# A change to a kernel

A Trainium2 kernel in raw Bass. Each change is traced through the code before it is run; then its result is given, and at the end why.

## The inputs

From the reference program:

~~~python
D_MODEL = 1024
BATCH = 1
SEQ = 256
DEPTH = 2
GRID_W = 64
ROPE_THETA = 10000.0
Q_BLOCK = 128
EPS = 1e-6
PLE_DIM = 256
MLA_HEADS = 8
MLA_Q_LORA = 256
MLA_KV_LORA = 128
MLA_NOPE = 64
MLA_ROPE = 32
MLA_V = 64
GLA_HEADS = 4
GLA_DK = 64
GLA_DV = 128
GLA_GATE_RANK = 16
GLA_GATE_NORM = 16.0
GLA_CHUNK = 64
GQA_HEADS = 16
GQA_KV_HEADS = 4
GQA_HEAD_DIM = 64
N_EXPERTS = 16
EC_CAPACITY_FACTOR = 2
EXPERT_FF = 1024
D_MIX = MLA_HEADS * MLA_V + GLA_HEADS * GLA_DV
EVEN_SPLITS = (MLA_Q_LORA, MLA_KV_LORA, MLA_ROPE,
               GLA_HEADS * GLA_DK, GLA_HEADS * GLA_DK, GLA_HEADS * GLA_DV,
               2 * GLA_GATE_RANK, GLA_HEADS * GLA_DV)
ODD_SPLITS = (GQA_HEADS * GQA_HEAD_DIM, GQA_KV_HEADS * GQA_HEAD_DIM, GQA_KV_HEADS * GQA_HEAD_DIM)
N_EVEN = (DEPTH + 1) // 2
N_ODD = DEPTH // 2
DEEPNORM_ALPHA = (2.0 * DEPTH) ** 0.25
DEEPNORM_BETA = (8.0 * DEPTH) ** -0.25
HEAD_DIM = 64
RET_HEADS = (3 * D_MODEL // 8) // HEAD_DIM
RET_CHUNK = 256
MOBA_TOPK = 3
def setup_inputs(seed=0):
    out = dict(first_inputs(seed))
    for name, value in second_inputs(seed + 1).items():
        if name != "x":
            out[name + "_2"] = value
    return out
def setup_inputs(seed=0):
    import zlib
    import numpy as np
    out = dict(_drawn_inputs(seed))
    spreads = {}
    factors = {'mla_q_norm': 8.0,
     'mla_kv_norm': 8.0,
     'gla_gate_w_fwd': 3.378,
     'gla_gate_b_fwd': 6.922,
     'gla_gate_w_bwd': 3.218,
     'gla_gate_b_bwd': 6.989,
     'gla_norm': 8.0,
     'gqa_q_norm': 8.0,
     'gqa_k_norm': 8.0,
     'ple_gate_b': 8.0,
     'ffn1_norm_2': 3.975,
     'conv_b_2': 2.946,
     'conv_ln_g_2': 28.35,
     'conv_ln_b_2': 26.001,
     'ffn2_norm_2': 5.069,
     'final_norm_2': 7.46,
     'mix_norm_2': 3.729}
    for name, (base, spread) in spreads.items():
        noise = np.random.default_rng([zlib.crc32(name.encode()), seed]).standard_normal(out[name].shape)
        drawn = base * np.exp(spread * noise) if base else spread * noise
        out[name] = __import__('jax').numpy.asarray(drawn.astype(out[name].dtype))
    for name, factor in factors.items():
        out[name] = (out[name] * factor).astype(out[name].dtype)
    return out
~~~

## The kernel

This version passes the check below. Parts that the changes do not touch are left out, as marked.

~~~python
import concourse.bass as bass
import concourse.mybir as mybir
import numpy as np
from concourse.alu_op_type import AluOpType as ALU
F32 = mybir.dt.float32
BF16 = mybir.dt.bfloat16
I32 = mybir.dt.int32
F32R = mybir.dt.float32r
ACT = mybir.ActivationFunctionType
AX = mybir.AxisListType.X
P = 128
SEQ = 256
TILES = SEQ // P
D = 1024
DC = D // P
# ... lines 16 to 37 left out
EXPERTS, FF, PLE_DIM = 16, 1024, 256
CAP = 2 * SEQ // EXPERTS
QUADS = 4
QW = FF // QUADS
# ... lines 42 to 46 left out
F_GROUPS = D_FF // FG
# ... lines 48 to 79 left out
class Signal:
    def __init__(self, nc, name):
        self.sem = nc.alloc_semaphore(name)
        self.base = 0
    def at(self, n):
        return self.base + n
    def advance(self, n):
        self.base += n
class Chain:
    def __init__(self, nc, name):
        self.sem = nc.alloc_semaphore(name)
# ... lines 91 to 95 left out
class WeightStream:
    def __init__(self, nc, ring):
        self.ring = ring
        self.arrived = [nc.alloc_semaphore(f"weights_arrived_{s}") for s in range(WEIGHT_SLOTS)]
        self.used = nc.alloc_semaphore("weights_used")
# ... lines 101 to 103 left out
    def add(self, loads, index, n_loads=1):
# ... lines 105 to 116 left out
    def issue(self, sp):
        for u in range(self.issued, min(self.taken + WEIGHT_SLOTS, len(self.units))):
            if u >= WEIGHT_SLOTS:
                sp.wait_ge(self.used, u - WEIGHT_SLOTS + 1)
# ... lines 121 to 126 left out
def plan_weights(nc, stream, t):
    def matrix(w, n, leading=0):
        widths = [min(BANK, n - n0) for n0 in range(0, n, BANK)]
        for i, width in enumerate(widths):
# ... lines 131 to 135 left out
            stream.add(loads, n0)
# ... lines 137 to 143 left out
    def experts(layer):
# ... lines 145 to 156 left out
        for e in range(EXPERTS):
            for part in parts:
                stream.add(part, e)
    def ffn(which, layer):
        wg, wu, wd = (t[f"ffn{which}_{k}_2"] for k in ("wg", "wu", "wd"))
        def up(slot, f0):
            halves = slot.rearrange("p (h c f) -> p h c f", h=2, c=DC)
            return [(halves[:, h], w[layer, :, bass.ds(f0, FG)].rearrange("(c p) f -> p c f", p=P))
                    for h, w in enumerate((wg, wu))]
# ... lines 166 to 168 left out
        for i in range(F_GROUPS):
            stream.add(up, i * FG, 2)
            stream.add(down, i * FG)
    for layer in range(DEPTH):
        if layer % 2 == 0:
            matrix(t["w_in_even"][0], EVEN_IN)
            stream.add(up_projections, 0, 2)
# ... lines 176 to 179 left out
        stream.add(ple_projection, layer)
        experts(layer)
    for layer in range(DEPTH):
        ffn(1, layer)
        matrix(t["w_in_2"][layer], IN_2, 2 * CONV_W)
        matrix(t["w_out_2"][layer], D)
        ffn(2, layer)
def build_program(nc, t, out):
    address = {}
    def sb(name, *dims, dtype=F32):
        made = nc.alloc_sbuf_tensor(name, [P, *dims], dtype)
        address[name] = nc.sbuf_base - int(np.prod(dims)) * (2 if dtype == BF16 else 4)
        return made
    ring = sb("weight_ring", WEIGHT_SLOTS, SLOT)
# ... lines 194 to 199 stand in the diff
    rope_mla = sb("rope_mla", TILES, 2, ROPE_A // 2)
    rope_gqa = sb("rope_gqa", TILES, 2, HD // 2)
    causal, group_mean = chunk_masks[:, 0, :], chunk_masks[:, 1, :]
    zeros_bf = sb("zeros_bf", BANK, dtype=BF16)
    half_power = sb("half_power", 32)
    norm_cols = sb("norm_cols", DC)
    routers = sb("routers", DEPTH, DC, EXPERTS)
    stat = sb("stat", 128)
    arena_size = 18552
    arena = sb("arena", arena_size)
    def over(name, below, word, *dims):
        return nc.alloc_sbuf_tensor_at(name, [P, *dims], F32R, offset=address[below] + 4 * word)
    HALF = DC // 2 * BANK
    PARTS_AT, GATE_LOW_AT = (arena_size - 4 * HALF) // 8 * 8, (arena_size - DC * SEQ) // 8 * 8
    x_hi, x_lo = over("x_hi", "x_cols", 0, DC, SEQ), over("x_lo", "mix_cols", 0, DC, SEQ)
    gate_parts = over("gate_hi", "mix_cols", 0, DC, SEQ), over("gate_lo", "arena", GATE_LOW_AT, DC, SEQ)
    mix_lo = over("mix_lo", "arena", 4096, DC, SEQ)
    w_parts, gate_w_parts = (tuple(over(f"{name}_{part}", "arena", at + i * 2 * HALF, 2, HALF)
                                   for i, part in enumerate(("hi", "lo")))
                             for name, at in (("w", PARTS_AT), ("gate_w", 0)))
    ONE_HOT_AT, REST_AT, ROUTER_AT, SQUARES_AT = 12544, 8192, 15712, 14336
    rows_hi, rows_lo = over("rows_hi", "x_cols", 0, TILES, D), over("rows_lo", "arena", REST_AT, TILES, D)
# ... lines 222 to 227 stand in the diff
    ps = nc.alloc_psum_tensor("psum", [P, 8, BANK], F32)
    signals = {}
    def signal(name):
        if name not in signals:
            signals[name] = Signal(nc, name)
        return signals[name]
    dve_chain, act_chain, pool_chain = (Chain(nc, n) for n in ("dve_chain", "act_chain", "pool_chain"))
    stream = WeightStream(nc, ring)
    plan_weights(nc, stream, t)
    params = signal("params_loaded")
    setup_loaded = signal("setup_loaded")
    routers_loaded = signal("routers_loaded")
    params_count = [0]
    class Arena:
        def __init__(self, at=0):
            self.at = at
        def take(self, *dims):
            n = int(np.prod(dims))
            assert self.at + n <= arena_size, (self.at, n)
# ... lines 247 to 284 left out
    def column_steps(src, high, low, gain=None, root_diag=None, roots_ready=None, rows_ready=None):
# ... lines 286 to 288 left out
        def turn(pe):
            setup_ready(pe)
            if roots_ready is not None:
# ... lines 292 to 299 left out
            for a in range(TILES):
                if rows_ready is not None:
# ... lines 302 to 306 left out
        def keep_high(act):
            if gain is not None:
                act.wait_ge(gains_loaded.sem, gains_loaded.at(16))
            for b in range(DC // 2):
                act.wait_ge(turned.sem, turned.at(b + 1))
                if gain is None:
# ... lines 313 to 318 left out
        def keep_low(dve):
            for b in range(DC // 2):
# ... lines 321 to 323 left out
                if gain is None:
# ... lines 325 to 332 left out
    def close_columns():
        signal("columns_turned").advance(DC // 2), signal("columns_high_kept").advance(DC // 2)
        columns_made.advance(DC // 2)
    def columns_ready(engine, banks=DC // 2):
        engine.wait_ge(columns_made.sem, columns_made.at(banks - DC // 2))
    def to_columns(block, src, high, low, first_high, load, first_low=None, rows_ready=None, cast_first=False):
# ... lines 339 to 353 left out
        def _(dve):
            keep_low(dve)
            if first_low is not None:
                first_low(dve)
        close_columns()
    class PartedProducts:
        def __init__(self, first, n, x_high, x_low, banks, parts=w_parts, freed=None,
                     x_made=None):
            self.first, self.n, self.x_high, self.x_low, self.banks, self.freed = first, n, x_high, x_low, banks, freed
# ... lines 363 to 369 left out
        def raw(self, i, half):
            n = DC // 2 * self.width(i)
            return stream.slot(self.first + i)[:, half * n:(half + 1) * n]
        def part_high(self, act, i, half):
            k = 2 * i + half
            if half == 0:
                stream.wait(act, self.first + i)
# ... lines 377 to 380 left out
        def part_low(self, dve, i, half):
            src = self.raw(i, half)
            dve.wait_ge(self.high.sem, self.high.at(2 * i + half + 1))
            dve.tensor_tensor(self.w_lo[:, half, 0:src.shape[-1]], src, self.w_hi[:, half, 0:src.shape[-1]].bitcast(F32),
                              ALU.subtract).then_inc(self.low.sem if half == 0 else stream.used, 1)
        def first_high(self, act):
            self.part_high(act, 0, 0), self.part_high(act, 0, 1)
        def products(self, pe, i, only=None):
            width = self.width(i)
            for half in (range(2) if only is None else (only,)):
                high, low = (w[:, half, 0:DC // 2 * width].rearrange("p (c n) -> p c n", c=DC // 2) for w in
                             (self.w_hi, self.w_lo))
                for w_part, x_parts in ((high, (self.x_high, self.x_low)), (low, (self.x_high,))):
                    if w_part is high:
                        pe.wait_ge(self.high.sem, self.high.at(2 * i + half + 1))
                        if i == 0 and self.x_made is not None:
                            pe.wait_ge(self.x_made.sem, self.x_made.at(half + 1))
                        elif i == 0:
                            columns_ready(pe, DC // 4 * (half + 1))
                    elif half == 0:
                        pe.wait_ge(self.low.sem, self.low.at(i + 1))
                    else:
                        pe.wait_ge(stream.used, self.first + i + 1)
                    for a in range(TILES):
                        k = TILES * i + a
                        if self.freed is not None and half == 0 and w_part is high and k >= len(self.banks):
                            pe.wait_ge(self.freed.sem, self.freed.at(k - len(self.banks) + 1))
                        for c in range(DC // 2):
                            cc = half * DC // 2 + c
                            for x_part in x_parts:
                                last = pe.matmul(ps[:, self.banks[k % len(self.banks)], 0:width],
                                                 x_part[:, cc, a * P:(a + 1) * P], w_part[:, c, :],
                                                 start=cc == 0 and w_part is high and x_part is self.x_high,
                                                 stop=cc == DC - 1 and w_part is low)
# ... lines 415 to 417 left out
        def close(self):
            self.high.advance(2 * self.units), self.low.advance(self.units), self.done.advance(2 * self.units)
    def projection(n, banks=(4, 5, 6, 7, 0, 1, 2, 3)):
        return PartedProducts(stream.taken, n, x_hi, x_lo, banks, freed=signal("projection_kept"))
    def project(block, job, dst, leading=0, extra=None, activated=None, more_loads=None):
# ... lines 423 to 427 left out
        def _(sp):
            stream.issue(sp)
            if more_loads is not None:
# ... lines 431 to 437 left out
        def _(act):
            def keep(i):
                job.wait(act, i)
                n0 = i * BANK - leading if i * BANK >= leading else n - leading + i * BANK
                for a in range(TILES):
                    bank = ps[:, banks[(TILES * i + a) % len(banks)], 0:job.width(i)]
                    split, function = activated.get(n0, (0, None))
                    if function is None:
# ... lines 446 to 467 left out
        freed.advance(units * TILES)
    def inverse_root(pool, dst, sums, count):
        n = dst.shape[-1]
        pool_chain.link(pool, pool.tensor_scalar(dst, sums, 1.0 / count, EPS, ALU.mult, ALU.add))
        return pool.tensor_tensor(dst, dst, half_power[:, 0:n], ALU.pow)
    def rotate(engine, first, second, cos, sin, scratch, chain=dve_chain):
        fs, sc, fc, ss = scratch
        engine.tensor_tensor(fc, first, cos, ALU.mult)
        engine.tensor_tensor(ss, second, sin, ALU.mult)
        engine.tensor_tensor(fs, first, sin, ALU.mult)
        chain.link(engine, engine.tensor_tensor(sc, second, cos, ALU.mult))
        engine.tensor_tensor(first, fc, ss, ALU.subtract)
        return engine.tensor_tensor(second, fs, sc, ALU.add)
    def norm_stats(dve, y, stats, h, a):
        return dve.bn_stats(stats[:, a, 6 * h:6 * h + 6], y[:, a, h * BANK:(h + 1) * BANK])
    def layer_norm_steps(dve, y, stats, wanted, got, centred):
# ... lines 484 to 490 left out
        for a in range(TILES):
# ... lines 492 to 494 left out
            dve.tensor_tensor(x[:, a, :], y[:, a, :], ln_params[:, 1, :], ALU.add).then_inc(x_written.sem, 1)
    def tile_ready(engine, a):
        engine.wait_ge(x_written.sem, x_written.at(a + 1 - TILES))
    def layer_norm_root(pool, stats, wanted, got):
        pool.wait_ge(wanted.sem, wanted.at(1))
        root = stats[:, :, 14:15]
        pool_chain.link(pool, pool.tensor_scalar(root, stats[:, :, 13:14], 1.0, EPS, ALU.mult, ALU.add))
# ... lines 502 to 509 left out
    def mix_products(job):
# ... lines 511 to 513 left out
        def dve_side(dve):
            for k in range(4):
                if k < 2:
                    chunks = slice(4 * k, 4 * k + 4)
                    dve_chain.link(dve, dve.tensor_copy(x_hi[:, chunks, :], mix_cols[:, chunks, :]))
                    dve.tensor_tensor(mix_lo[:, chunks, :], mix_cols[:, chunks, :], x_hi[:, chunks, :].bitcast(F32),
# ... lines 520 to 522 left out
    def mix_out_norm(block):
        wanted, got, centred = (signal(s) for s in ("root_wanted", "root_ready", "tile_centred"))
        job = PartedProducts(stream.take(2), D, x_hi, mix_lo, range(4), x_made=signal("mix_parts_made"))
# ... lines 526 to 541 left out
        def _(dve):
            dve_side(dve)
            params_ready(dve)
            for h in range(2):
                job.wait(dve, h)
                cols = slice(h * BANK, (h + 1) * BANK)
                for a in range(TILES):
                    last = dve.scalar_tensor_tensor(out=y[:, a, cols], in0=x[:, a, cols], scalar=ALPHA,
                                                    in1=ps[:, 2 * h + a, :], op0=ALU.mult, op1=ALU.add)
# ... lines 551 to 559 left out
        job.x_made.advance(2), wanted.advance(1), got.advance(1), centred.advance(1)
        x_written.advance(TILES)
        return gate_job
    def attention(heads, q_of, k_of, v_of, mix_head, scale, masked, mem, beside=None):
# ... lines 564 to 575 left out
        with nc.Block() as block:
# ... lines 577 to 618 left out
            def _(dve):
                def peaks(h):
                    dve.wait_ge(scores.sem, scores.at(h + 1))
                    src = ps[:, h % deep, :].rearrange("p (a k) -> p a k", a=TILES)
                    if masked:
# ... lines 624 to 626 left out
                        for a in range(TILES):
                            last = dve.tensor_tensor(e_buf[:, h % deep, a, a * P:(a + 1) * P],
                                                     src[:, a, a * P:(a + 1) * P], causal, ALU.add)
                        dve_chain.link(dve, last)
                        for a in range(TILES):
                            last = dve.tensor_reduce(small[:, h % deep, a, 0:1], e_buf[:, h % deep, a, 0:keys(a)], AX,
# ... lines 633 to 653 left out
            def _(act):
# ... lines 655 to 674 left out
                def store(h):
                    act.wait_ge(summed.sem, summed.at(h + 1))
                    act.copy(mix_cols[:, (mix_head + h) // 2, :], ps[:, 6 + h // 2 % 2, 0:SEQ]).then_inc(stored.sem, 1)
# ... lines 678 to 706 left out
    def latent_attention(h):
# ... lines 708 to 733 left out
        with nc.Block() as block:
# ... lines 735 to 744 left out
            def _(act):
# ... lines 746 to 768 left out
                for a in range(TILES):
                    if a == 0:
                        act.wait_ge(ready.sem, ready.at(1))
                    else:
                        act.wait_ge(stream.used, unit + 1)
# ... lines 774 to 794 left out
            def _(pe):
# ... lines 796 to 817 left out
                for a in range(TILES):
# ... lines 819 to 827 left out
                    last.then_inc(ready.sem if a == 0 else stream.used, 1)
# ... lines 829 to 836 left out
            def _(dve):
# ... lines 838 to 851 left out
                dve.scalar_tensor_tensor(out=soft, in0=log_a, scalar=-2.0, in1=logits, op0=ALU.mult,
                                         op1=ALU.add).then_inc(logits_taken.sem, 1)
# ... lines 854 to 873 left out
    def gla(h, base, log_a, gain):
# ... lines 875 to 895 left out
        with nc.Block() as block:
# ... lines 897 to 900 left out
            def _(pe):
# ... lines 902 to 942 left out
                for a in range(TILES):
                    for hd in range(GLA_HEADS):
# ... lines 945 to 949 left out
                        for d in range(2):
                            pe.matmul(ps[:, bank, cols], att[:, 2 * d + hh, 2 * pr + a, :],
                                      h[:, a, O_GV + hd * DV:O_GV + (hd + 1) * DV], start=d == 0, stop=False,
                                      skip_group_check=True)
# ... lines 954 to 966 left out
            def _(act):
                act.activation(gate, h[:, :, O_GR:O_GR + GLA_HEADS * DV], ACT.Silu).then_inc(silus.sem, 1)
# ... lines 969 to 1085 left out
    def odd_mixer(block):
# ... lines 1087 to 1122 left out
        def sum_heads(dve, g):
            n = TILES * group_heads[g]
            dve.wait_ge(squared.sem, squared.at(g + 1))
            dve.tensor_reduce(stat_of(g, 0), squares[:, 0:n * HD].rearrange("p (h d) -> p h d", d=HD), AX,
                              ALU.add).then_inc(summed.sem, 1)
# ... lines 1128 to 1210 left out
    def experts(block, layer, job, next_high):
# ... lines 1212 to 1214 left out
        assert mem.at == REST_AT
# ... lines 1216 to 1218 left out
        silu_g = mem.take(QW)
        hidden = mem.take(QW)
# ... lines 1221 to 1223 left out
        assert loop_end == ONE_HOT_AT
# ... lines 1225 to 1235 left out
        assert mem.at == ROUTER_AT and ROUTER_AT + 2 * DC * EXPERTS <= GATE_LOW_AT
# ... lines 1237 to 1239 left out
        four_hot = [mix_cols[:, :, :].rearrange("p c q -> p (c q)"), Arena(GATE_LOW_AT).take(DC * SEQ)]
# ... lines 1241 to 1276 left out
        def _(pe):
            passes = ((router_hi, gate_hi), (router_hi, gate_lo), (router_lo, gate_hi))
            columns_ready(pe)
            pe.wait_ge(router_low_kept.sem, router_low_kept.at(1))
            for c in range(DC):
                for k, (w_part, x_part) in enumerate(passes):
                    last = pe.matmul(ps[0:EXPERTS, 0, 0:SEQ], w_part[:, c, :], x_part[:, c, :],
                                     start=c == 0 and k == 0, stop=c == DC - 1 and k == len(passes) - 1)
# ... lines 1285 to 1310 left out
            for c in range(DC):
                if c >= 4:
                    pe.wait_ge(kept.sem, kept.at(c - 3))
                for a in range(TILES):
                    for part in (rows_hi, rows_lo):
                        last = pe.matmul(ps[:, c % 4, :], part[:, a, bass.ds(c, P, DC)], one_hot[:, a, :],
                                         start=a == 0 and part is rows_hi,
                                         stop=a == TILES - 1 and part is rows_lo)
# ... lines 1319 to 1333 left out
            for h in range(2):
                for a in range(TILES):
# ... lines 1336 to 1339 left out
                    last.then_inc(stream.used if (h, a) == (1, 1) else ple_v.sem, 1)
# ... lines 1341 to 1363 left out
        def _(dve):
# ... lines 1365 to 1371 left out
            dve_chain.link(dve, dve.tensor_reduce(top, lg, AX, ALU.max))
            dve.tensor_tensor(aff, lg, wide(top), ALU.subtract).then_inc(maxed.sem, 1)
            dve.wait_ge(exped.sem, exped.at(1))
            dve_chain.link(dve, dve.tensor_reduce(total, aff, AX, ALU.add))
# ... lines 1376 to 1389 left out
            dve_chain.link(dve, dve.tensor_tensor_scan(rank[0:EXPERTS, :], ones[0:EXPERTS, :],
                                                       chosen[0:EXPERTS, :], 0.0, ALU.mult, ALU.add))
# ... lines 1392 to 1414 left out
            for h in range(2):
                for a in range(TILES):
                    cols = slice(h * BANK, (h + 1) * BANK)
                    dve.tensor_tensor(rest[:, a, cols], bias[:, cols], ps[:, 4 + 2 * h + a, :],
                                      ALU.add).then_inc(biased.sem, 1)
            for h in range(2):
                for a in range(TILES):
                    dve.wait_ge(ple_s.sem, ple_s.at(2 * h + a + 1))
                    if (h, a) == (1, 1):
                        dve.wait_ge(stream.used, ple_unit + 1)
# ... lines 1425 to 1432 left out
        for s in (logits, affs, turned, ranked, turned_back, hot, exped, ple_p, ple_pk, logit_rows, logit_kept,
                  router_high, router_low_kept):
            s.advance(1)
        job.close()
        rows_high.advance(1), maxed.advance(1), ones_made.advance(1), four.advance(2)
        biased.advance(4), ple_s.advance(4), ple_v.advance(3), ple_added.advance(1)
        gathered.advance(DC), kept.advance(DC), spread_s.advance(EXPERTS // 2), spread_kept.advance(EXPERTS // 2)
        first = stream.take(6 * EXPERTS)
        assert stream.issued == first + WEIGHT_SLOTS
        token_set, back_set, silued, hid, h_turned, h_kept, part_0, part_1 = (signal(s) for s in (
            "expert_tokens_set", "scatter_rows_set", "expert_gates_activated", "expert_hidden_ready",
            "expert_hidden_turned", "expert_hidden_kept", "partial_0_kept", "partial_1_kept"))
        used = stream.used
# ... lines 1446 to 1448 left out
        def _(sp):
            with sp.Fori(0, EXPERTS - 1) as e:
                for k in range(6):
                    sp.wait_ge(used, e * 6 + (first + k + 1))
                    stream.load(sp, first + k, e + 1)
            stream.issued = first + 6 * EXPERTS
            stream.issue(sp)
        @block.tensor
        def _(pe):
            pe.wait_ge(spread_kept.sem, spread_kept.at(0))
            for b in range(4):
                pe.matmul(ps[:, b, :], zeros_bf[:, 0:P], zeros_bf[:, :], start=True, stop=False,
                          skip_group_check=True)
            pe.wait_ge(ple_added.sem, ple_added.at(0))
            with pe.Fori(0, EXPERTS) as e:
                pe.wait_ge(token_set.sem, e + token_set.at(1))
                for k in range(4):
                    u = first + k
# ... lines 1467 to 1473 left out
                    last.then_inc(used, 1)
                pe.wait_ge(hid.sem, e + hid.at(1))
                for i in range(2):
                    last = pe.transpose(ps[:, 4, i * P:(i + 1) * P], hidden[:, bass.ds(i, P, 2)], ident[:, :])
                last.then_inc(h_turned.sem, 1)
                pe.wait_ge(h_kept.sem, e + h_kept.at(1))
                for k in range(2):
                    u = first + 4 + k
# ... lines 1482 to 1490 left out
                    last.then_inc(used, 1)
                pe.wait_ge(back_set.sem, e + back_set.at(1))
                for h, part in enumerate((part_0, part_1)):
                    pe.wait_ge(part.sem, e + part.at(1))
                    for a in range(TILES):
                        last = pe.matmul(ps[:, 2 * h + a, :], back_now[:, a * P:(a + 1) * P],
                                         partial[:, h * BANK:(h + 1) * BANK], start=False, stop=False,
                                         skip_group_check=True)
                    last.then_inc(scattered.sem, 1)
        @block.scalar
        def _(act):
            with act.Fori(0, EXPERTS) as e:
                act.wait_ge(used, e * 6 + (first + 2))
                act.activation(silu_g, ps[:, 4, 0:QW], ACT.Silu).then_inc(silued.sem, 1)
                act.wait_ge(h_turned.sem, e + h_turned.at(1))
                act.copy(hc, ps[:, 4, 0:2 * P].rearrange("p (i q) -> p i q", i=2)).then_inc(h_kept.sem, 1)
                act.wait_ge(used, e * 6 + (first + 6))
                act.copy(partial[:, 0:BANK], ps[:, 6, :]).then_inc(part_0.sem, 1)
        @block.vector
        def _(dve):
            dve.wait_ge(ple_added.sem, ple_added.at(0))
            for a in range(TILES):
                last = dve.scalar_tensor_tensor(out=rest[:, a, :], in0=x[:, a, :], scalar=ALPHA, in1=rest[:, a, :],
                                                op0=ALU.mult, op1=ALU.add)
            dve_chain.link(dve, last)
            with dve.Fori(0, EXPERTS) as e:
                dve.wait_ge(silued.sem, e + silued.at(1))
                dve.wait_ge(used, e * 6 + (first + 4))
                dve.tensor_tensor(hidden, silu_g, ps[:, 5, 0:QW], ALU.mult).then_inc(hid.sem, 1)
                dve.wait_ge(used, e * 6 + (first + 6))
                dve.tensor_copy(partial[:, BANK:], ps[:, 7, :]).then_inc(part_1.sem, 1)
        @block.gpsimd
        def _(pool):
            pool.wait_ge(kept.sem, kept.at(0))
            pool.wait_ge(spread_kept.sem, spread_kept.at(0))
            with pool.Fori(0, EXPERTS) as e:
                pool.wait_ge(used, e * 6 + (first - 2))
                pool.tensor_copy(tokens_now.rearrange("p c (u s) -> p c u s", u=1),
                                 picked_cols[:, :, bass.ds(e, 1), :]).then_inc(token_set.sem, 1)
                pool.wait_ge(used, e * 6 + (first + 1))
                pool.tensor_copy(back_now.rearrange("p (u q) -> p u q", u=1),
                                 spread_back[:, bass.ds(e, 1), :]).then_inc(back_set.sem, 1)
        for s in (token_set, back_set, silued, hid, h_turned, h_kept, part_0, part_1):
            s.advance(EXPERTS)
        scattered.advance(2 * EXPERTS)
# ... lines 1536 to 1538 left out
        def _(dve):
            params_ready(dve)
            for h in range(2):
                dve.wait_ge(scattered.sem, scattered.at(h + 1 - 2))
                for a in range(TILES):
                    cols = slice(h * BANK, (h + 1) * BANK)
                    last = dve.tensor_tensor(rest[:, a, cols], rest[:, a, cols], ps[:, 2 * h + a, :], ALU.add)
# ... lines 1546 to 1557 left out
        wanted.advance(1), got.advance(1), centred.advance(1)
        x_written.advance(TILES)
# ... lines 1560 to 1567 left out
    def rms_columns(block, gain_row, diag_at, more_high=None, more_params=()):
        root_diag = Arena(diag_at).take(TILES, P)
        rooted, spread_out = signal("root_ready"), signal("root_diagonals_ready")
        turn, keep_high, keep_low = column_steps(x, x_hi, x_lo, gain=norm_cols, root_diag=root_diag,
                                                 roots_ready=spread_out)
        @block.sync
        def _(sp):
            columns_ready(sp)
# ... lines 1576 to 1585 left out
        def _(act):
            sum_squares(act)
            keep_high(act)
            if more_high is not None:
# ... lines 1590 to 1600 left out
            inverse_root(pool, square_roots, square_sums, D).then_inc(rooted.sem, 1)
        rooted.advance(1), spread_out.advance(1), squared.advance(1), gains_loaded.advance(16)
        close_columns()
    def ffn_up_weights(unit):
        return stream.slot(unit).rearrange("p (h c f) -> p h c f", h=2, c=DC)
    def first_ffn_high(act):
        stream.wait(act, stream.taken)
        act.copy(up_hi[:, 0], ffn_up_weights(stream.taken)[:, :, :, 0:P]).then_inc(signal("up_high_kept").sem, 1)
    def ffn(block, gain_row, next_high):
        mem = Arena(13312)
        silu_g = mem.take(2, SEQ)
        hidden = mem.take(2, SEQ)
        steps_total = 2 * F_GROUPS
        first = stream.taken
        used = stream.used
# ... lines 1616 to 1621 stand in the diff
        def shifted(r, per_trip, value):
            return value if isinstance(r, int) else r * per_trip + value
        def up_weights(k):
            return ffn_up_weights(first + k // 2 * 2)[:, :, :, k % 2 * P:k % 2 * P + P]
        def down_weights(k):
            return stream.slot(first + k // 2 * 2 + 1)[:, k % 2 * D:(k % 2 + 1) * D]
        def arrived(engine, u, r):
            value = stream.value[u]
            step = stream.value[u + WEIGHT_SLOTS] - value if u + WEIGHT_SLOTS < first + 2 * F_GROUPS else 0
            engine.wait_ge(stream.arrived[u % WEIGHT_SLOTS], shifted(r, step, value))
        rms_columns(block, gain_row, arena_size - TILES * P)
        stream.take(2 * F_GROUPS)
        assert stream.issued == first + WEIGHT_SLOTS
        def all_steps(engine, step, last, before_loop=None):
            step(0, 0), step(1, 0)
            if before_loop is not None:
                before_loop()
            with engine.Fori(0, trips) as r:
                for k in range(2, 2 + body):
                    step(k, r)
            for k in range(2 + trips * body, last):
                step(k, 0)
        @block.sync
        def _(sp):
            def reload(u, r):
                sp.wait_ge(used, r * WEIGHT_SLOTS + (u - WEIGHT_SLOTS + 1))
# ... lines 1648 to 1650 left out
            with sp.Fori(0, loads) as r:
                for k in range(WEIGHT_SLOTS):
                    reload(first + WEIGHT_SLOTS + k, r)
            stream.issued = first + WEIGHT_SLOTS * (loads + 1)
            stream.issue(sp)
        @block.tensor
        def _(pe):
            def clear_sums():
                for b in range(4):
                    pe.matmul(ps[:, b, :], zeros_bf[:, 0:P], zeros_bf[:, :], start=True, stop=False,
                              skip_group_check=True)
            def down(k, r):
                f = k % 2
                if f == 0:
                    pe.wait_ge(lo_down.sem, shifted(r, body // 2, lo_down.at(k // 2 + 1)))
                else:
                    pe.wait_ge(used, shifted(r, body, first + k // 2 * 2 + 2))
                pe.wait_ge(made.sem, shifted(r, 3 * body, made.at(3 * k + 3)))
                for a in range(TILES):
                    rows = slice(a * P, (a + 1) * P)
                    for x_part, w_part in ((hid_hi, down_hi), (hid_hi, down_lo), (hid_lo, down_hi)):
                        for h in range(2):
                            last = pe.matmul(ps[:, 2 * h + a, :], x_part[:, f, rows],
                                             w_part[:, f, h * BANK:(h + 1) * BANK], start=False, stop=False,
                                             skip_group_check=True)
                last.then_inc(down_done.sem, 1)
            def up(k, r):
# ... lines 1678 to 1699 stand in the diff
                    down(k - 2, r)
                if k < steps_total:
                    up(k, r)
            all_steps(pe, step, steps_total + 2, clear_sums)
        @block.scalar
        def _(act):
            def high_up(k, r):
                if k % 2 == 0:
                    arrived(act, first + k // 2 * 2, r)
                if k >= 2:
                    act.wait_ge(up_done.sem, shifted(r, body, up_done.at(k - 1)))
                act.copy(up_hi[:, k % 2], up_weights(k)).then_inc(hi_up.sem, 1)
            def high_down(k, r):
                if k % 2 == 0:
                    arrived(act, first + k // 2 * 2 + 1, r)
                if k >= 2:
                    act.wait_ge(down_done.sem, shifted(r, body, down_done.at(k - 1)))
                act.copy(down_hi[:, k % 2], down_weights(k)).then_inc(hi_down.sem, 1)
            def step(k, r):
                if k >= 1:
                    high_down(k - 1, r)
# ... lines 1721 to 1730 stand in the diff
        @block.vector
        def _(dve):
            def low_up(k, r):
                dve.wait_ge(hi_up.sem, shifted(r, body, hi_up.at(k + 1)))
                dve.tensor_tensor(up_lo[:, k % 2], up_weights(k), up_hi[:, k % 2].bitcast(F32), ALU.subtract
                                  ).then_inc(lo_up.sem if k % 2 == 0 else used, 1)
            def low_down(k, r):
                dve.wait_ge(hi_down.sem, shifted(r, body, hi_down.at(k + 1)))
                dve.tensor_tensor(down_lo[:, k % 2], down_weights(k), down_hi[:, k % 2].bitcast(F32), ALU.subtract
# ... lines 1740 to 1748 stand in the diff
                dve.tensor_copy(hid_hi[:, f, :], hidden[:, f, :]).then_inc(made.sem, 1)
                dve.wait_ge(made.sem, shifted(r, 3 * body, made.at(3 * k + 2)))
                dve.tensor_tensor(hid_lo[:, f, :], hidden[:, f, :], hid_hi[:, f, :].bitcast(F32),
                                  ALU.subtract).then_inc(made.sem, 1)
            def step(k, r):
                if k >= 1:
                    low_down(k - 1, r)
                if k + 1 < steps_total:
                    low_up(k + 1, r)
                if k < steps_total:
                    hidden_parts(k, r)
            low_up(0, 0)
            all_steps(dve, step, steps_total + 1)
            dve.wait_ge(down_done.sem, down_done.at(steps_total))
            for a in range(TILES):
                for h in range(2):
                    cols = slice(h * BANK, (h + 1) * BANK)
                    last = dve.scalar_tensor_tensor(out=x[:, a, cols], in0=ps[:, 2 * h + a, :], scalar=0.5,
                                                    in1=x[:, a, cols], op0=ALU.mult, op1=ALU.add)
                last.then_inc(x_written.sem, 1)
        for s in (hi_up, hi_down, up_done, down_done, silued):
# ... lines 1770 to 1775 stand in the diff
        act.wait_ge(down_done.sem, down_done.at(2 * F_GROUPS))
        projection(IN_2, MIXER_BANKS).part_high(act, 0, 0)
    def second_mixer(block, layer):
        mem = Arena()
        z = mem.take(TILES, IN_2)
        conv_mem = Arena(mem.at)
        decay = mem.take(RET_HEADS, TILES, SEQ)
        acc = mem.take(2, SEQ)
        conv_norm = mem.take(2, 2)
        assert mem.at <= PARTS_AT
        conv_pad = conv_mem.take(2, KERNEL - 1 + SEQ)
        taps = conv_mem.take(CONV_W)
        tap_cols = conv_mem.take(2, KERNEL + 1)
        qk_cols = mem.take(4 * RW // P, SEQ)
        after = mem.at
# ... lines 1791 to 1794 left out
        assert mem.at <= arena_size - 2 * SEQ
# ... lines 1796 to 1830 left out
        def add_tap(dve, j):
            for c in range(2):
# ... lines 1833 to 1835 left out
                if j == 0:
                    last = dve.tensor_scalar(acc[:, c, :], window, tap_cols[:, c, 0:1],
                                             tap_cols[:, c, KERNEL:KERNEL + 1], ALU.mult, ALU.add)
                else:
                    last = dve.scalar_tensor_tensor(out=acc[:, c, :], in0=window, scalar=tap_cols[:, c, j:j + 1],
                                                    in1=acc[:, c, :], op0=ALU.mult, op1=ALU.add)
# ... lines 1842 to 1854 left out
        project(block, job, z, leading=2 * CONV_W, extra={"tensor": conv_on_tensor, "scalar": conv_on_scalar, "vector": conv_on_vector,
                   "gpsimd": conv_on_gpsimd},
            activated={o_ca: (CONV_W, ACT.Sigmoid), o_rg // BANK * BANK: (o_rg % BANK, ACT.Silu)})
        tapped.advance(2 * KERNEL)
        for s in (gated, conv_turned, conv_kept, padded):
            s.advance(1)
        def heads():
# ... lines 1862 to 1919 left out
            turned.advance(n_chunks // 2)
            for s in (rotated_ret, rotated_moba, means, centre_ready, sq, variances, rooted):
                s.advance(1)
# ... lines 1923 to 1933 left out
            class Retention:
                @staticmethod
                def tensor(pe, step):
# ... lines 1937 to 1960 left out
                    elif step is None:
# ... lines 1962 to 1968 left out
                def vector(dve, step):
# ... lines 1970 to 1983 left out
                    elif step == 1:
                        dve.wait_ge(outs_kept.sem, outs_kept.at(1))
                        dve.tensor_reduce(sums.rearrange("p (a h) -> p a h", a=TILES),
                                          squares.rearrange("p a (h d) -> p a h d", d=HD), AX,
                                          ALU.add).then_inc(summed.sem, 1)
# ... lines 1989 to 1997 left out
                def scalar(act, step):
                    if step == -1:
                        params_ready(act)
                        act.wait_ge(scaled.sem, scaled.at(1))
                        for c in range(2):
                            act.activation(mix_cols[:, 2 * rc + c, :], centred[:, c, :], ACT.Silu,
# ... lines 2004 to 2007 left out
                    elif step is None:
                        act.wait_ge(mixed.sem, mixed.at(1))
                        act.copy(mix_cols[:, 0:2, :], ps[:, 0, :].rearrange("p (c q) -> p c q", c=2))
                        act.copy(mix_cols[:, 2, :], ps[:, 1, 0:SEQ])
# ... lines 2012 to 2020 left out
            ret_scores.advance(RET_HEADS), decayed.advance(RET_HEADS), outs.advance(RET_HEADS)
            for s in (scaled, outs_kept, summed, rooted, normed, mixed):
                s.advance(1)
        return heads
    def mix_out(block):
        job = PartedProducts(stream.take(2), D, x_hi, mix_lo, range(4), x_made=signal("mix_parts_made"))
# ... lines 2027 to 2038 left out
        def _(dve):
            dve_side(dve)
            for h in range(2):
                job.wait(dve, h)
                for a in range(TILES):
                    cols = slice(h * BANK, (h + 1) * BANK)
                    last = dve.tensor_tensor(x[:, a, cols], x[:, a, cols], ps[:, 2 * h + a, :], ALU.add)
# ... lines 2046 to 2048 left out
        job.x_made.advance(2), x_written.advance(TILES)
# ... lines 2050 to 2121 left out
~~~

## The check

Each version is built for the chip and then run in the instruction-level simulator with its race detector on. The run must end, and the outputs must be finite and agree with the reference within bounds. A version can fail by a data race, a semaphore race, a deadlock, NaN or inf, wrong values, a read of memory that it has not written, or a refusal by the build. The simulator fills memory that was never written with NaN and refuses most reads of bytes that still belong to an earlier tile.

## Change 1, to the kernel above

~~~diff
--- before.py
+++ after.py
@@ -194,6 +194,7 @@
     x = sb("x", TILES, D)
     x_cols = sb("x_cols", DC, SEQ)
     mix_cols = sb("mix_cols", DC, SEQ)
+    assert address["mix_cols"] == address["x_cols"] + 4 * DC * SEQ
     ln_params = sb("ln_params", 2, D)
     ident = sb("ident", P)
     chunk_masks = sb("chunk_masks", 4, P)
@@ -222,6 +223,7 @@
     router_hi, router_lo = (over(f"router_{part}", "arena", ROUTER_AT + i * DC * EXPERTS, DC, EXPERTS)
                             for i, part in enumerate(("hi", "lo")))
     one_hot = over("one_hot", "arena", ONE_HOT_AT, TILES, EXPERTS * CAP)
+    x_both = over("x_both", "x_cols", 0, 2, DC, SEQ)
     up_hi, up_lo = over("up_hi", "arena", 0, 2, 2, DC, P), over("up_lo", "arena", 4096, 2, 2, DC, P)
     down_hi, down_lo = over("down_hi", "arena", 8192, 2, D), over("down_lo", "arena", 10240, 2, D)
     hid_hi, hid_lo = over("hid_hi", "arena", 12288, 2, SEQ), over("hid_lo", "arena", 12800, 2, SEQ)
@@ -1616,6 +1618,7 @@
         names = ("up_high_kept", "up_low_kept", "down_high_kept", "down_low_kept", "up_products_ready",
                  "down_products_done", "ffn_gates_activated", "hidden_parts_made")
         hi_up, lo_up, hi_down, lo_down, up_done, down_done, silued, made = (signal(n) for n in names)
+        joined = signal("gate_and_up_joined")
         body = WEIGHT_SLOTS
         trips = (steps_total - 4) // body
         assert trips * body == steps_total - 4
@@ -1678,22 +1681,25 @@
                 f = k % 2
                 pe.wait_ge(hi_up.sem, shifted(r, body, hi_up.at(k + 1)))
                 if k >= 2:
-                    pe.wait_ge(made.sem, shifted(r, 3 * body, made.at(3 * k - 5)))
-                for h in range(2):
-                    for w_part, x_parts in ((up_hi, (x_hi, x_lo)), (up_lo, (x_hi,))):
-                        if w_part is up_lo and h == 0:
-                            if f == 0:
-                                pe.wait_ge(lo_up.sem, shifted(r, body // 2, lo_up.at(k // 2 + 1)))
-                            else:
-                                pe.wait_ge(used, shifted(r, body, first + k // 2 * 2 + 1))
-                        for c in range(DC):
-                            if k == 0 and h == 0 and w_part is up_hi and c % 2 == 0:
-                                columns_ready(pe, c // 2 + 1)
-                            for x_part in x_parts:
-                                last = pe.matmul(ps[:, 4 + f, h * SEQ:(h + 1) * SEQ], w_part[:, f, h, c, :],
-                                                 x_part[:, c, :],
-                                                 start=c == 0 and w_part is up_hi and x_part is x_hi,
-                                                 stop=c == DC - 1 and w_part is up_lo)
+                    pe.wait_ge(joined.sem, shifted(r, 2 * body, joined.at(2 * k - 2)))
+                passes = [(h, w_part) for h in range(2) for w_part in (up_hi, up_lo)]
+                if k == 0:
+                    passes.sort(key=lambda one: one[1] is up_lo)
+                for h, w_part in passes:
+                    if w_part is up_lo and h == 0:
+                        if f == 0:
+                            pe.wait_ge(lo_up.sem, shifted(r, body // 2, lo_up.at(k // 2 + 1)))
+                        else:
+                            pe.wait_ge(used, shifted(r, body, first + k // 2 * 2 + 1))
+                    for c in range(DC):
+                        if k == 0 and h == 0 and w_part is up_hi and c % 2 == 0:
+                            columns_ready(pe, c // 2 + 1)
+                        if w_part is up_hi:
+                            last = pe.matmul(ps[:, 4 + 2 * f + h, :], w_part[:, f, h, c, :], x_both[:, :, c, :],
+                                             start=c == 0, stop=False, skip_group_check=True)
+                        else:
+                            last = pe.matmul(ps[:, 4 + 2 * f + h, 0:SEQ], w_part[:, f, h, c, :], x_hi[:, c, :],
+                                             start=False, stop=c == DC - 1, skip_group_check=True)
                 last.then_inc(up_done.sem, 1)
             def step(k, r):
                 if k >= 2:
@@ -1721,10 +1727,8 @@
                 if k + 1 < steps_total:
                     high_up(k + 1, r)
                 if k < steps_total:
-                    act.wait_ge(up_done.sem, shifted(r, body, up_done.at(k + 1)))
-                    if k >= 2:
-                        act.wait_ge(made.sem, shifted(r, 3 * body, made.at(3 * k - 5)))
-                    act.activation(silu_g[:, k % 2, :], ps[:, 4 + k % 2, 0:SEQ], ACT.Silu).then_inc(silued.sem, 1)
+                    act.wait_ge(joined.sem, shifted(r, 2 * body, joined.at(2 * k + 1)))
+                    act.activation(silu_g[:, k % 2, :], silu_g[:, k % 2, :], ACT.Silu).then_inc(silued.sem, 1)
             all_steps(act, step, steps_total + 1)
             if next_high is not None:
                 next_high(act)
@@ -1740,9 +1744,13 @@
                                   ).then_inc(lo_down.sem if k % 2 == 0 else used, 1)
             def hidden_parts(k, r):
                 f = k % 2
+                dve.wait_ge(up_done.sem, shifted(r, body, up_done.at(k + 1)))
+                for h, joint in enumerate((silu_g, hidden)):
+                    dve.tensor_reduce(joint[:, f, :], ps[:, 4 + 2 * f + h, :].rearrange("p (t q) -> p q t", t=2), AX,
+                                      ALU.add).then_inc(joined.sem, 1)
+                dve.wait_ge(joined.sem, shifted(r, 2 * body, joined.at(2 * k + 2)))
                 dve.wait_ge(silued.sem, shifted(r, body, silued.at(k + 1)))
-                dve.tensor_tensor(hidden[:, f, :], silu_g[:, f, :], ps[:, 4 + f, SEQ:2 * SEQ],
-                                  ALU.mult).then_inc(made.sem, 1)
+                dve.tensor_tensor(hidden[:, f, :], silu_g[:, f, :], hidden[:, f, :], ALU.mult).then_inc(made.sem, 1)
                 if k >= 2:
                     dve.wait_ge(down_done.sem, shifted(r, body, down_done.at(k - 1)))
                 dve.wait_ge(made.sem, shifted(r, 3 * body, made.at(3 * k + 1)))
@@ -1770,6 +1778,7 @@
             s.advance(steps_total)
         x_written.advance(TILES)
         lo_up.advance(F_GROUPS), lo_down.advance(F_GROUPS), made.advance(3 * steps_total)
+        joined.advance(2 * steps_total)
     MIXER_BANKS = (4, 5, 0, 1, 2, 3)
     def first_mixer_high(act):
         down_done = signal("down_products_done")
~~~

### Trace

1. The diff by hunks.
 - An assert that `mix_cols` starts 4·DC·SEQ = 8192 bytes after `x_cols`.
 - `x_both`, F32R `[P, 2, 8, 256]`, laid at the base of `x_cols`.
 - Signal `gate_and_up_joined`.
 - PE `up`: the wait on `made` becomes one on `joined`; banks `4 + f` become `4 + 2 * f + h`; the high pass is 512 wide; pass order changes at k = 0.
 - ACT: waits on `up_done` and `made` are dropped; Silu runs in place on `silu_g`.
 - DVE: two `tensor_reduce` out of PSUM into `silu_g` and `hidden`; the product is in place on `hidden`.
 - `joined.advance(2 * steps_total)`.

2. Address of `x_both`. `x_cols` and `mix_cols` are adjacent `sb` calls, each 8·256·4 = 8192 bytes per partition. `address[name]` is `nc.sbuf_base` minus the size, so the assert holds when no padding lies between; 8192 is a round multiple. `x_hi` is at `x_cols` word 0 and `x_lo` at `mix_cols` word 0. Hence `x_both[:, 0]` is `x_hi` and `x_both[:, 1]` is `x_lo`.

3. Who writes those bytes? Nothing writes under the name `x_both`; `keep_high` and `keep_low` write `x_hi` and `x_lo`, both F32R, through `rms_columns`. Bytes and dtype agree, and aliasing by offset is how all `over` tensors work. Whether the builder wants an F32R matmul operand written under its own name is not stated by the printed lines; the Trainium skill does not say. This remains a residual risk, not a finding.

4. Legality of the wide matmul. Moving operand `x_both[:, :, c, :]` is `[128, 2, 256]`, with free strides 2048 and 1 elements, 512 columns. Output `ps[:, bank, :]` is 512 fp32, one bank. The skill's PSUM page gives ≤512 output columns in one bank per matmul, so the limit is met exactly. Step 2048 stays inside the tensor's 4096-element row. The output is 2-D and the input 3-D with equal counts; the printed lines do not show a shape rule against it.

5. Accumulation. For each h the high pass at c = 0 has `start=True` and clears its own bank only; c = 1..7 add. The low pass writes columns 0:256 with `start=False` onto set bits. Could k = 0's reordered passes clear a partial sum? Order there is (0,hi), (1,hi), (0,lo), (1,lo), in banks 4, 5, 4, 5. The start for h = 1 hits bank 5, so bank 4 survives. Columns 256:512 never see `stop`, but `skip_group_check=True` is set and `last_mm` has no effect in hardware; the down sums also end without it. Left half = w_hi·x_hi + w_lo·x_hi, right half = w_hi·x_lo. Their sum is the old three-term product.

6. Waits for operands in the new order. At k = 0, `columns_ready(pe, c // 2 + 1)` runs for h = 0 high, so by the end all four column banks are made, before h = 1. `columns_made` was already guarding reads of `x_lo`, which the old order used at the same point. The `lo_up` wait sits at (0,lo), before both low passes in either order. For odd k it waits `used` at the same value as before.

7. PSUM banks. Even k uses 4 and 5, odd k 6 and 7; `down` uses 0 to 3. Could k = 0 overwrite banks holding untaken column transposes? The transposes' banks are left out. Bank 4 is first written after the same `columns_ready(pe, 1)` as before; bank 5 and then 6 and 7 come only after `columns_ready(pe, 4)`, when every transposed bank has been consumed. Thus the added banks are entered later than the danger.

8. PE reuse of a bank. Step k overwrites step k−2's pair. DVE gives two increments per step, so step k−2's end is 2(k−2)+2 = 2k−2, as waited. k = 2 waits 2 (both reduces of step 0). In the loop, with `body` steps per trip, the shift is `2 * body` per trip. The last, k = steps_total−1, waits 2·steps_total−4. Only DVE now reads these banks, so ACT needs no cover. Counts are right.

9. ACT. It waits `joined.at(2 * k + 1)`: at k = 0, one increment, the reduce into `silu_g[:, 0]`. A later count implies the earlier reduces, since DVE waits for 2k+2 before going on. Lost waits: `up_done(k+1)` is implied, as DVE waits it before the reduce. `made(3k−5)` protected `silu_g[f]` from step k−2's product; DVE waited on `made.at(3 * k + 1)` in step k−2 before reaching step k, so it is implied too. `high_up` keeps its own `up_done.at(k - 1)`.

10. DVE same-engine hazards. Reduce to `silu_g[f]` at step k against the product of k−2: closed by the `made.at(3k+1)` wait. Is `hidden[f]`, rewritten earlier than before, still being read by `hid_lo` of step k−2? PE's step k runs `down(k - 2)` first, waiting `made.at(3 * (k-2) + 3)`, and only then `up(k)`, whose `up_done` DVE awaits before the reduces. At k = 2, PE needs made 3 before up_done reaches 3. That orders the write after the read. The product reads `silu_g` after `silued` and `hidden` after `joined` 2k+2; it writes each element over itself.

11. Operands of the reduce. Input view `p q t` from PSUM, `[128, 256, 2]`, fp32, one PSUM input; output `[128, 256]` fp32 in SBUF. The `AX, ALU.add` argument form is the one in `sum_heads`.

12. Deadlock at a middle step k. DVE runs `low_down(k-1)`, `low_up(k+1)`, then waits `up_done(k+1)`. ACT issues `high_up(k+1)` before its `joined` wait, needing `up_done(k)`. PE's `up(k)` needs `lo_up` of DVE step k−1, `joined` of step k−2, and `down(k-2)`, whose low half is in DVE step k−1. Then reduce, Silu, product follow one way. At k = 0, `low_up(0, 0)` precedes all steps. No cycle.

13. Ends. `joined` totals 2·steps_total, matching the advance, and DVE alone increments it. `first_mixer_high` waits all `down_done`, behind every `silu_g` and `hidden` access. A following `up_hi` write on ACT comes after `joined` of the last step, hence after the last `up_done`.

14. Weighing. No race, miscount or wrong value appeared. The riskiest new access is the reduce rewriting `hidden[f]`, closed by PE's `made.at(3 * k + 3)` wait in `down` ahead of `up_done`. What remains is builder behaviour towards the `x_both` alias and the 3-D moving operand, so a build refusal is the lesser possibility; the version is expected to pass.

Verdict before the run: it passes the check (chance of passing: 80 in 100).

### Result

The version read memory that it had not written, or went out of bounds.

~~~text
RuntimeError: Attempt to read data for sbuf tensor x_both_63 (id: 35) accessed memory that's potentially conflicting with
  - x_hi_49 (line 212, 
~~~

## Trying a fix

The cut message names the reader, `x_both_63` (id 35), and one other tensor, `x_hi_49`; 212 is x_hi's line, by count the allocation inside `over`. Step 3 left this alias as a residual risk. `rms_columns` hands `x_hi` and `x_lo` to `column_steps`, so those bytes are filled under two separately allocated names. The change then reads them through `x_both[:, :, c, :]`, a third allocation that nothing ever writes, so the bytes still belong to `x_hi`; a wait would not alter that. `x_lo` has the same slip. The repair must give the writers and the wide read one allocation. Doing it at the definition covers the narrow `x_hi` reads, both projections and the mixers too, whereas renaming only the matmul operand would undo the wide pass.

~~~diff
--- before.py
+++ after.py
@@ -213,5 +213,6 @@
     HALF = DC // 2 * BANK
     PARTS_AT, GATE_LOW_AT = (arena_size - 4 * HALF) // 8 * 8, (arena_size - DC * SEQ) // 8 * 8
-    x_hi, x_lo = over("x_hi", "x_cols", 0, DC, SEQ), over("x_lo", "mix_cols", 0, DC, SEQ)
+    x_both = over("x_both", "x_cols", 0, 2, DC, SEQ)
+    x_hi, x_lo = x_both[:, 0, :, :], x_both[:, 1, :, :]
     gate_parts = over("gate_hi", "mix_cols", 0, DC, SEQ), over("gate_lo", "arena", GATE_LOW_AT, DC, SEQ)
     mix_lo = over("mix_lo", "arena", 4096, DC, SEQ)
@@ -224,5 +225,4 @@
                             for i, part in enumerate(("hi", "lo")))
     one_hot = over("one_hot", "arena", ONE_HOT_AT, TILES, EXPERTS * CAP)
-    x_both = over("x_both", "x_cols", 0, 2, DC, SEQ)
     up_hi, up_lo = over("up_hi", "arena", 0, 2, 2, DC, P), over("up_lo", "arena", 4096, 2, 2, DC, P)
     down_hi, down_lo = over("down_hi", "arena", 8192, 2, D), over("down_lo", "arena", 10240, 2, D)
~~~

The halves are now written and read as views of one allocation, at the same addresses and with the same waits. Sliced views are already sliced and bitcast elsewhere, and `x_part is self.x_high` still compares one object. The risks are a left-out line that needs a tensor handle, ownership tracked more coarsely than bytes where `mix_cols` is read beside `x_hi`, and a race report on the strided read at k = 0. The shared `arena` argues against the second, so a pass is likely. Chance of passing: 80 in 100.

The patched version passed the check.

The run confirms that one allocation with `x_hi` and `x_lo` as its views satisfies the simulator; it was not run on a chip. Addresses, instructions and waits are unchanged, so the patch only quiets an ownership check and gives up no overlap or part of the change. "a third allocation that nothing ever writes" is shown for printed lines only; what the views do in left-out lines was likewise presumed. The two hunks were tested together.

## Why change 1 failed

The deciding rule is the check's own: most reads are refused where the bytes "still belong to an earlier tile", and an equal address and dtype do not transfer them. Before the change `up` read the columns through `x_hi` and `x_lo`, the same names that `rms_columns` gives to `column_steps` to fill. The change's address assert and the unchanged `columns_ready` waits indicate that a chip would read the intended words; only the checker objects.

The trace in hindsight. Step 3 had the fact in hand, that "Nothing writes under the name `x_both`", and set it aside because "aliasing by offset is how all `over` tensors work". That was assumed. The overlays whose writers are printed are written under their own names: `up_hi` by `act.copy(up_hi[:, k % 2], up_weights(k))`, `down_lo` by the subtract in `low_down`. Set against the check's stated refusal, the missing writer gave the failure before the run.

Step 3 also cast the doubt as a question for the builder, and step 14 carried it on as a possible build refusal; the refusal belongs to the simulator's read. Step 14 also called the reduce that rewrites `hidden[f]` the riskiest new access, where the read through `x_both` was the one that failed. Step 7's claim that every transposed bank is consumed after `columns_ready(pe, 4)` rests partly on lines left out.

The deciding counts and orders hold: the sums in step 5, the `joined` waits in steps 8 and 9, and the order on `hidden` in step 10. The patched version keeps all those lines and passes.

To carry over. When a change lays a new tensor name over the bytes of live tensors in this simulator, check that something writes those bytes through that name before its first read; equal addresses do not satisfy it, while slices of one tensor do.
